# A change to a kernel

A Trainium2 kernel in Tile. Each change is traced through the code before it is run; then its result is given, and at the end why.

## The inputs

From the reference program:

~~~python
D_MODEL = 1024
BATCH = 1
SEQ = 256
DEPTH = 1
MOBA_HEAD_DIM = 64
MOBA_HEADS = (D_MODEL // 2) // MOBA_HEAD_DIM
MOBA_WIDTH = MOBA_HEADS * MOBA_HEAD_DIM
MOBA_BLOCK = 256
MOBA_TOPK = 3
Q_BLOCK = 128
GLA_HEADS = 4
GLA_VAL_DIM = (D_MODEL // 2) // GLA_HEADS
GLA_KEY_DIM = GLA_VAL_DIM // 2
GLA_VWIDTH = GLA_HEADS * GLA_VAL_DIM
GLA_KWIDTH = GLA_HEADS * GLA_KEY_DIM
GLA_GATE_RANK = 16
GLA_GATE_TAU = 16.0
GLA_CHUNK = 64
MIX_WIDTH = MOBA_WIDTH + GLA_VWIDTH
IN_COLS = 3 * MOBA_WIDTH + 2 * GLA_KWIDTH + 2 * GLA_VWIDTH + GLA_GATE_RANK
D_FF = 256 * ((8 * D_MODEL // 3 + 255) // 256)
CONV_WIDTH = 3
ROPE_THETA = 10000.0
EPS = 1e-6
MIX_WIDTH_2 = 256
CONV_K = 3
GMLP_GROUPS = 4
GMLP_CHUNK = 128
HEAD_DIM = 64
SB_HEADS = MIX_WIDTH_2 // HEAD_DIM
FOX_HEADS = MIX_WIDTH_2 // HEAD_DIM
N_BRANCH = 4
FFN_HIDDEN = -(-8 * D_MODEL // (3 * 256)) * 256
N_IN = sum(IN_SPLIT_SIZES)
_drawn_inputs = setup_inputs
def setup_inputs(seed=0):
    out = dict(first_inputs(seed))
    for name, value in second_inputs(seed + 1).items():
        if name != "x":
            out[name + "_2"] = value
    return out
def setup_inputs(seed=0):
    import zlib
    import numpy as np
    out = dict(_drawn_inputs(seed))
    spreads = {}
    factors = {'gla_norm_g': 4.744,
     'ffn_norm_g': 3.013,
     'conv_b': 3.082,
     'gmlp_ln_g_2': 5.066,
     'gmlp_ln_b_2': 22.05,
     'fox_q_norm_g_2': 7.994,
     'fox_k_norm_g_2': 8.0,
     'b_spatial_2': 2.783,
     'norm_ffn_g_2': 2.798}
    for name, (base, spread) in spreads.items():
        noise = np.random.default_rng([zlib.crc32(name.encode()), seed]).standard_normal(out[name].shape)
        drawn = base * np.exp(spread * noise) if base else spread * noise
        out[name] = __import__('jax').numpy.asarray(drawn.astype(out[name].dtype))
    for name, factor in factors.items():
        out[name] = (out[name] * factor).astype(out[name].dtype)
    return out
~~~

## The kernel

This version passes the check below. Parts that the changes do not touch are left out, as marked.

~~~python
from contextlib import ExitStack
import numpy as np
import concourse.bass as bass
import concourse.tile as tile
from concourse import mybir
from concourse._compat import with_exitstack
F32 = mybir.dt.float32
F32R = mybir.dt.float32r
BF = mybir.dt.bfloat16
I32 = mybir.dt.int32
AF = mybir.ActivationFunctionType
ALU = mybir.AluOpType
AX = mybir.AxisListType
PSUM = bass.MemoryType.PSUM
D, T, FF = 1024, 256, 2816
KD, KF = D // 128, FF // 128
EPS = 1e-6
NEG = -1.0e30
CHUNK = 64
AHEAD = 4
WARM = 14
LEVELS = (1, 2, 4, 8, 16, 32)
N_PIECES = 12 + 4 + 22 + 11 + 11 + 16 + 4 + 4 + 22 + 11
_SM = {}
_n = 0
for _name, _w in (("g_attn", 8), ("g_ffn", 8), ("g_fin", 8), ("g_mix", 8), ("g_ffn2", 8),
                  ("w_glr", 128), ("g_gla", 4), ("conv_w", 132), ("conv_b", 44), ("conv2", 6), ("ln_g", 256),
                  ("ln_b", 256), ("b_s", 256), ("fq_g", 1), ("fk_g", 1), ("f_b", 1),
                  ("w_s", 512), ("w_f", 32)):
    _SM[_name] = (_n, _w)
    _n += _w
SM_W = _n
SM_FIRST = 40
_CS = {}
# ... lines 35 to 39 left out
CS_W = _n
@with_exitstack
def block_kernel(ctx: ExitStack, tc: tile.TileContext, xT, wst, sm_d, cs_d, lv_d, gup_d, out, dbg=None):
    nc = tc.nc
    V, S, G, PE = nc.vector, nc.scalar, nc.gpsimd, nc.tensor
    dbg = dbg or {}
    def pool(name, bufs, **kw):
        return tc.tile_pool(name=name, bufs=bufs, reuse_waits="tile", **kw)
    const = ctx.enter_context(tc.tile_pool(name="const", bufs=1))
    raws = ctx.enter_context(tc.tile_pool(name="raws", bufs=3))
    parts = ctx.enter_context(tc.tile_pool(name="parts", bufs=5))
    resid = ctx.enter_context(tc.tile_pool(name="resid", bufs=1))
    mmp = ctx.enter_context(tc.tile_pool(name="mmp", bufs=4, space=PSUM))
    atp = ctx.enter_context(tc.tile_pool(name="atp", bufs=4, space=PSUM))
    def mm_tile():
        return mmp.tile([128, 512], F32, name="mm", tag="mm")
    def at_tile():
        return atp.tile([128, 512], F32, name="at", tag="at")
    def f32(ap):
        return ap.bitcast(F32)
    X = resid.tile([128, KD, T], F32, name="X")
    sm = const.tile([128, SM_W], F32, name="sm")
    cs = const.tile([128, CS_W], F32, name="cs")
    lv = const.tile([128, len(LEVELS), 64], I32, name="lv")
    gup = const.tile([17, 256], F32, name="gup")
    nc.scalar.dma_start(out=sm[:, :SM_FIRST], in_=sm_d[:, :SM_FIRST])
    def load_x(a, b):
        nc.sync.dma_start(out=X[:, a:b, :], in_=xT[:, a:b, :])
    def late_loads():
        nc.sync.dma_start(out=cs, in_=cs_d)
        nc.sync.dma_start(out=sm[:, SM_FIRST:], in_=sm_d[:, SM_FIRST:])
        nc.sync.dma_start(out=lv, in_=lv_d)
        nc.sync.dma_start(out=gup, in_=gup_d)
    def par(name):
        o, w = _SM[name]
        return sm[:, o:o + w]
    def cst(name):
        o, w = _CS[name]
        return cs[:, o:o + w]
    ident = cst("ident")
    ones = const.tile([128, 128], F32, name="ones")
    V.memset(ones, 1.0)
    warm = const.tile([128, 1], F32, name="warm")
# ... lines 83 to 86 left out
    nones = const.tile([128, 128], F32, name="nones")
    V.memset(nones, -1.0)
    class Stream:
        def __init__(self):
            self.loaded, self.split, self.used = 0, 0, 0
            self.raw, self.hl = {}, {}
        def load_to(self, n, first=False):
            while self.loaded < min(n, N_PIECES):
                i = self.loaded
                self.raw[i] = raws.tile([128, 2048], F32, name="raw", tag="raw")
                if first:
                    for c in (0, 512):
                        nc.sync.dma_start(out=self.raw[i][:, c:c + 512], in_=wst[i][:, c:c + 512])
# ... lines 100 to 105 left out
        def split_to(self, n):
            while self.split < min(n, 2 * N_PIECES):
                i, h = divmod(self.split, 2)
                self.load_to(i + 3)
                hi = parts.tile([128, 1024], F32R, name="hi", tag="hi")
                lo = parts.tile([128, 1024], F32R, name="lo", tag="lo")
# ... lines 112 to 118 left out
        def tiles(self, n=1):
            h, t = divmod(self.used, 8)
            assert t + n <= 8
            self.split_to(h + AHEAD)
            self.used += n
            self.hl.pop(h - 1, None)
            hi, lo = self.hl[h]
            return hi[:, t * 128:(t + n) * 128], lo[:, t * 128:(t + n) * 128]
    st = Stream()
    load_x(0, 1)
    st.load_to(1, first=True)
    st.load_to(2)
    late_loads()
    identb = const.tile([128, 128], BF, name="identb")
    V.tensor_copy(identb, ident)
    causalb = const.tile([128, 128], BF, name="causalb")
    V.tensor_copy(causalb, cst("causal"))
    def mm3(ps, lh, ll, rh, rl, start, stop, **kw):
        PE.matmul(ps, lh, rh, start=start, stop=False, **kw)
        PE.matmul(ps, lh, rl, start=False, stop=False, **kw)
        PE.matmul(ps, ll, rh, start=False, stop=stop, **kw)
    def fm(ps, xh, xl, ks, start=True, stop=True, **kw):
        ks = list(ks)
        for n, k in enumerate(ks):
            wh, wl = st.tiles()
            mm3(ps, wh, wl, xh[:, k, :], xl[:, k, :], start and n == 0, stop and n == len(ks) - 1, **kw)
    def fm_pair(ps, xh, xl):
        for n, (a, k) in enumerate([(a, k) for a in range(2) for k in range(KD - 1)] + [(0, KD - 1), (1, KD - 1)]):
            wh, wl = st.tiles()
            mm3(ps[:, a * T:(a + 1) * T], wh, wl, xh[:, k, :], xl[:, k, :], n == 0, k == KD - 1,
                skip_group_check=True)
    def tm(dests, xh, xl):
        ws = [st.tiles(2) for _ in range(KD)]
        for i, ps in enumerate(dests):
            t = slice(i * 128, (i + 1) * 128)
            for k, (wh, wl) in enumerate(ws):
                mm3(ps, xh[:, k, t], xl[:, k, t], wh, wl, k == 0, k == KD - 1)
    def split_from(h, l, src):
        S.copy(h, src)
        V.tensor_tensor(l, src, f32(h), op=ALU.subtract)
    def bcast(cols, n, width, wk):
        b = wk.tile([128, n, width], F32, name="bc", tag="bc", bufs=2)
        V.tensor_copy(b, cols[:, :, None].to_broadcast([128, n, width]))
        return b.rearrange("p n w -> p (n w)")
    def rstd_cols(ssq, n, scale, wk):
        v, r, t = (wk.tile([128, n], F32, name=m, tag=m, bufs=4) for m in ("rv", "rc", "rt"))
        V.tensor_scalar(v, ssq, scale, EPS, op0=ALU.mult, op1=ALU.add)
        S.activation(r, v, AF.Sqrt)
        V.reciprocal(r, r)
        V.tensor_tensor(t, r, r, op=ALU.mult)
        V.tensor_tensor(t, t, v, op=ALU.mult)
        V.tensor_scalar(t, t, -0.5, 1.5, op0=ALU.mult, op1=ALU.add)
        V.tensor_tensor(r, r, t, op=ALU.mult)
        return r
    def token_sums(rows):
        ps = at_tile()
        for i in range(2):
            PE.matmul(ps[:, i:i + 1], rows[:, i * 128:(i + 1) * 128], ones[:, 0:1], start=True, stop=True)
        return ps[:, 0:2]
    def spread(r, wk):
        pb = at_tile()
        for i in range(2):
            b = bcast(r[:, i:i + 1], 1, 128, wk)
            PE.matmul(pb[:, i * 128:(i + 1) * 128], b, ident, start=True, stop=True)
        rb = wk.tile([128, T], F32, name="rb", tag="rb", bufs=2)
        S.copy(rb, pb[:, :T])
        return rb
    class SumSq:
        def __init__(self, wk, tag):
            self.wk, self.n = wk, 0
            self.s = wk.tile([128, T], F32, name="ss" + tag, tag="ss" + tag, bufs=1)
        def add(self, src, scale=1.0):
            if self.n == 0:
                S.activation(self.s, src, AF.Square, scale=scale)
            else:
                q = self.wk.tile([128, T], F32, name="sq", tag="sq", bufs=3)
                S.activation(q, src, AF.Square, scale=scale)
                G.tensor_tensor(self.s, self.s, q, op=ALU.add)
            self.n += 1
    def scaled(k, g, xh, xl):
        S.activation(xh[:, k, :], X[:, k, :], AF.Identity, scale=g[:, k:k + 1])
        V.scalar_tensor_tensor(xl[:, k, :], X[:, k, :], g[:, k:k + 1], f32(xh[:, k, :]), op0=ALU.mult,
                               op1=ALU.subtract)
    def normed(rb, g, xh, xl, wk):
        for k in range(KD):
            t = wk.tile([128, T], F32, name="xt", tag="xt", bufs=3)
            V.tensor_tensor(t, X[:, k, :], rb, op=ALU.mult)
            S.activation(xh[:, k, :], t, AF.Identity, scale=g[:, k:k + 1])
            V.scalar_tensor_tensor(xl[:, k, :], t, g[:, k:k + 1], f32(xh[:, k, :]), op0=ALU.mult,
                                   op1=ALU.subtract)
    bigs = ctx.enter_context(tc.tile_pool(name="bigs", bufs=1))
    def new_x():
        return (bigs.tile([128, KD, T], F32R, name="xh", tag="xh"), bigs.tile([128, KD, T], F32R, name="xl", tag="xl"))
    def new_y():
        return (bigs.tile([128, KD, T], F32R, name="yh", tag="yh"), bigs.tile([128, KD, T], F32R, name="yl", tag="yl"))
    nwk = ctx.enter_context(tc.tile_pool(name="nwk", bufs=1))
    bg = []
    def pump(n=1):
        for _ in range(n):
            for g in list(bg):
                try:
                    next(g)
                    break
                except StopIteration:
                    bg.remove(g)
    def drain(*gs):
        for g in (gs or list(bg)):
            for _ in g:
                pass
            if g in bg:
                bg.remove(g)
    def log_sig(z, wk, tag, shape, n=2):
        a = wk.tile(shape, F32, name=tag, tag=tag, bufs=n)
        S.activation(a, z, AF.Abs)
        S.activation(a, a, AF.Exp, scale=-1.0)
        S.activation(a, a, AF.Ln, bias=1.0)
        return a
    def softmax_pv(scs, pts, scale, wk, vs_, done):
        Ps = []
        for hd in range(2):
            sc = scs[hd]
            mx = wk.tile([128, 2], F32, name="mx", tag="mx", bufs=4)
            V.tensor_reduce(mx[:, 0:1], sc[:, 0:128], axis=AX.X, op=ALU.max)
            V.tensor_reduce(mx[:, 1:2], sc[:, 128:384], axis=AX.X, op=ALU.max)
            V.tensor_scalar(mx, mx, -scale, None, op0=ALU.mult)
            P = wk.tile([128, 384], F32, name="P", tag="P", bufs=3)
            sums = wk.tile([128, 2], F32, name="sums", tag="sums", bufs=4)
            for i, c in ((0, slice(0, 128)), (1, slice(128, 384))):
                S.activation(P[:, c], sc[:, c], AF.Exp, bias=mx[:, i:i + 1], scale=scale, accum_out=sums[:, i:i + 1])
            V.reciprocal(sums, sums)
            for i, c in ((0, slice(0, 128)), (1, slice(128, 384))):
                if hd:
                    V.tensor_scalar(P[:, c], P[:, c], sums[:, i:i + 1], None, op0=ALU.mult)
                else:
                    S.activation(P[:, c], P[:, c], AF.Copy, scale=sums[:, i:i + 1])
            Ps.append(P)
            yield
        PTs = []
        for hd in range(2):
            for j in range(3):
                PE.transpose(pts[hd][:, j * 128:(j + 1) * 128], Ps[hd][:, j * 128:(j + 1) * 128], ident)
            PT = wk.tile([128, 384], F32, name="PT", tag="PT", bufs=3)
            S.copy(PT, pts[hd][:, 0:384])
            PTs.append(PT)
            yield
        po = pts[0]
        for hd in range(2):
            o = po[hd * 64:(hd + 1) * 64, :T]
            PE.matmul(o, vs_[hd][0], PTs[hd][:, 0:256], start=True, stop=False, skip_group_check=True)
            PE.matmul(o[:, 128:256], vs_[hd][1], PTs[hd][:, 256:384], start=False, stop=True, skip_group_check=True)
        yield
        done(po[:, :T])
        yield
    class Boundary:
        def __init__(self, g, sums=None):
            self.g = g
            self.h, self.l = new_y()
            self.ss = SumSq(nwk, "a")
            self.s2, self.g2 = (SumSq(nwk, "b"), sums) if sums is not None else (None, None)
        def add(self, d, ps):
            V.tensor_tensor(X[:, d, :], X[:, d, :], ps, op=ALU.add)
            scaled(d, self.g, self.h, self.l)
            self.ss.add(X[:, d, :])
            if self.s2 is not None:
                self.s2.add(X[:, d, :], scale=self.g2[:, d:d + 1])
        def finish(self):
            r = rstd_cols(token_sums(self.ss.s), 2, 1.0 / D, nwk)
            self.r1 = r
            if self.s2 is not None:
                rr = nwk.tile([128, 2], F32, name="rr")
                V.tensor_tensor(rr, r, r, op=ALU.mult)
                V.tensor_tensor(rr, rr, token_sums(self.s2.s), op=ALU.mult)
                r2 = rstd_cols(rr, 2, 1.0 / D, nwk)
                r = nwk.tile([128, 2], F32, name="r12")
                V.tensor_tensor(r, self.r1, r2, op=ALU.mult)
            self.r = r
            self.rb = spread(r, nwk)
        def normed(self):
            self.xh, self.xl = new_x()
            normed(self.rb, self.g, self.xh, self.xl, nwk)
    with pool("first", 1) as wk:
        ss = SumSq(nwk, "a")
        xh, xl = new_x()
        for k in range(KD):
            scaled(k, par("g_attn"), xh, xl)
            if k == 0:
                st.split_to(1)
        for k in range(KD):
            ss.add(X[:, k, :])
        gqk = wk.tile([128, 4, T], F32, name="gqk", tag="u4")
        gq, gk = gqk[:, 0:2], gqk[:, 2:4]
        pss = []
        for n in range(2):
            pss.append(mm_tile())
            if n == 0:
                fm_pair(pss[-1], xh, xl)
                r = rstd_cols(token_sums(ss.s), 2, 1.0 / D, nwk)
                rb = spread(r, nwk)
            else:
                for j in range(2):
                    fm(pss[-1][:, j * T:(j + 1) * T], xh, xl, range(KD))
        rbb = rb[:, None, :].to_broadcast([128, 2, T])
        V.scalar_tensor_tensor(gq, pss[0].rearrange("p (a t) -> p a t", a=2), 0.125, rbb, op0=ALU.mult, op1=ALU.mult)
        V.tensor_tensor(gk, pss[1].rearrange("p (a t) -> p a t", a=2), rbb, op=ALU.mult)
        yh, yl = new_y()
        cosr = wk.tile([128, T], F32, name="cosr")
        sinr = wk.tile([128, T], F32, name="sinr")
        V.tensor_tensor(cosr, cst("cos"), rb, op=ALU.mult)
        V.tensor_tensor(sinr, cst("sin"), rb, op=ALU.mult)
        wgh = wk.tile([128, 128], F32R, name="wgh")
        wgl = wk.tile([128, 128], F32R, name="wgl")
        split_from(wgh, wgl, par("w_glr"))
        pg = at_tile()
        for k in range(KD):
            mm3(pg[:16, :T], wgh[:, k * 16:(k + 1) * 16], wgl[:, k * 16:(k + 1) * 16], xh[:, k, :], xl[:, k, :],
                k == 0, k == KD - 1)
        glr = wk.tile([17, T], F32, name="glr")
        V.memset(glr, 1.0)
        V.tensor_tensor(glr[:16], pg[:16, :T], rb[:16], op=ALU.mult)
        AT = wk.tile([128, 2, 4, 128], F32, name="AT")
        OFF = wk.tile([128, 4, 128], F32, name="OFF")
        gv = wk.tile([128, 2, 512], F32, name="gv")
        sg = wk.tile([128, 4, T], F32, name="sg")
        Gc = wk.tile([128, 2, T], F32, name="Gc")
        def gla():
            la = wk.tile([128, 2, 256], F32, name="la", tag="E", bufs=2)
            pz = at_tile()
            for i in range(2):
                PE.matmul(pz[:, i * 256:(i + 1) * 256], glr[:, i * 128:(i + 1) * 128], gup, start=True, stop=True)
            pzv = pz.rearrange("p (i f) -> p i f", i=2)
            l1 = log_sig(pzv, wk, "Dl", [128, 2, 256])
            V.scalar_tensor_tensor(la, pzv, 0.0, l1, op0=ALU.min, op1=ALU.subtract)
            yield
            pG = at_tile()
            for a in range(2):
                for i in range(2):
                    PE.matmul(pG[:, a * 256 + i * 128:a * 256 + (i + 1) * 128], la[:, i, a * 128:(a + 1) * 128],
                              cst("tri16"), start=True, stop=True)
            S.copy(Gc.rearrange("p a t -> p (a t)"), pG)
            yield
            gf, qf, kf = (t.rearrange("p a t -> p (a t)") for t in (Gc, gq, gk))
            qk = wk.tile([128, 512], F32, name="qk", tag="Kl", bufs=2)
            V.tensor_tensor(qk, qf, kf, op=ALU.mult)
# ... lines 362 to 366 left out
            dg = wk.tile([128, 8], F32, name="dg")
# ... lines 368 to 371 left out
            Qb = [wk.tile([128, 2, 2, 2, 64], F32, name=f"Qb{n}") for n in range(2)]
            for q_ in Qb:
                G.memset(q_, 0.0)
            for n, h in enumerate(LEVELS):
                Dl = wk.tile([128, 512], F32, name="Dl", tag="Dl", bufs=2)
# ... lines 377 to 381 left out
                E = wk.tile([128, 512], F32, name="E", tag="E", bufs=2)
                S.activation(E, Dl, AF.Exp)
                Kl = wk.tile([128, 512], F32, name="Kl", tag="Kl", bufs=2)
                G.tensor_tensor(Kl, kf, E, op=ALU.mult)
                qv, ev = (t.rearrange("p (x n two h) -> p x n two h", x=4, two=2, h=h) for t in (qf, E))
                Q = Qb[n % 2]
# ... lines 388 to 396 left out
                        PE.matmul(pmv[:, i, a, :], Kl[:, a * 256 + i * 128:a * 256 + (i + 1) * 128],
                                  Q[:, a, i].rearrange("p e u -> p (e u)"), start=True, stop=True)
                yield
                o = AT.rearrange("p i e (n two h) -> p (i e) n two h", two=2, h=h)[:, :, :, 1, :]
                V.copy_predicated(o, lv[:, n, None, :].to_broadcast([128, 8, 64]).rearrange(
                    "p e (n h) -> p e n h", h=h), pm.rearrange("p (e n h) -> p e n h", e=8, h=h))
                yield
            gc = Gc.rearrange("p a (i c t) -> p (a i) c t", i=2, c=2)
            last = gc[:, :, 0, 63:64]
            Dl = wk.tile([128, 512], F32, name="Dl", tag="Dl", bufs=2)
            dc = Dl.rearrange("p (x c t) -> p x c t", c=2, t=64)
            V.tensor_tensor(dc[:, :, 0, :], last.to_broadcast([128, 4, 64]), gc[:, :, 0, :], op=ALU.subtract)
            V.tensor_copy(dc[:, :, 1, :], gc[:, :, 1, :])
            E = wk.tile([128, 512], F32, name="E", tag="E", bufs=2)
            S.activation(E, Dl, AF.Exp)
            ec = E.rearrange("p (x c t) -> p x c t", c=2, t=64)
            kc, qc = (t.rearrange("p a (i c t) -> p (a i) c t", i=2, c=2) for t in (gk, gq))
            Kl = wk.tile([128, 512], F32, name="Kl", tag="Kl", bufs=2)
            kl = Kl.rearrange("p (x t) -> p x t", t=128)[:, :, :64]
            V.tensor_tensor(kl, kc[:, :, 0, :], ec[:, :, 0, :], op=ALU.mult)
            Q = Qb[0]
            for hd in range(2):
                rows = slice(hd * 64, (hd + 1) * 64)
                V.tensor_tensor(Q[rows, :, :, hd, :].rearrange("p a i t -> p (a i) t"), qc[rows, :, 1, :],
                                ec[rows, :, 1, :], op=ALU.mult)
            yield
            pm = at_tile()
            pmv = pm.rearrange("p (i a u) -> p i a u", i=2, a=2)
            for i in range(2):
                for a in range(2):
                    PE.matmul(pmv[:64, i, a, :], kl[:, a * 2 + i, :], Q[:, a, i].rearrange("p e u -> p (e u)"),
                              start=True, stop=True)
            yield
            S.copy(AT.rearrange("p i e t -> p (i e) t")[:64, :, 64:], pm[:64].rearrange("p (e u) -> p e u", e=8))
            ga = Gc.rearrange("p a (c t) -> p a c t", c=4)
            lasts = ga[:, :, :, 63:64]
            l01 = wk.tile([128, 2, 1], F32, name="l01")
            V.tensor_tensor(l01, lasts[:, :, 0, :], lasts[:, :, 1, :], op=ALU.add)
            Dl = wk.tile([128, 512], F32, name="Dl", tag="Dl", bufs=2)
            d4 = Dl.rearrange("p (a c t) -> p a c t", a=2, c=4)
            V.tensor_tensor(d4[:, :, 0, :], l01.to_broadcast([128, 2, 64]), ga[:, :, 0, :], op=ALU.subtract)
            V.tensor_tensor(d4[:, :, 1, :], lasts[:, :, 1, :].to_broadcast([128, 2, 64]), ga[:, :, 1, :],
                            op=ALU.subtract)
            V.tensor_copy(d4[:, :, 2, :], ga[:, :, 2, :])
            V.tensor_tensor(d4[:, :, 3, :], lasts[:, :, 2, :].to_broadcast([128, 2, 64]), ga[:, :, 3, :], op=ALU.add)
            E = wk.tile([128, 512], F32, name="E", tag="E", bufs=2)
            S.activation(E, Dl, AF.Exp)
            e2 = E.rearrange("p (a t) -> p a t", a=2)
            Kl = wk.tile([128, 512], F32, name="Kl", tag="Kl", bufs=2)
            k2 = Kl.rearrange("p (a t) -> p a t", a=2)[:, :, :128]
            V.tensor_tensor(k2, gk[:, :, :128], e2[:, :, :128], op=ALU.mult)
            Q2 = wk.tile([128, 2, 2, 128], F32, name="Q2")
            G.memset(Q2, 0.0)
            for hd in range(2):
                rows = slice(hd * 64, (hd + 1) * 64)
                V.tensor_tensor(Q2[rows, :, hd, :], gq[rows, :, 128:], e2[rows, :, 128:], op=ALU.mult)
            yield
            pm = at_tile()
            for a in range(2):
                PE.matmul(pm[:, a * 256:(a + 1) * 256], k2[:, a, :], Q2[:, a].rearrange("p e t -> p (e t)"),
                          start=True, stop=True)
            S.copy(OFF.rearrange("p e t -> p (e t)"), pm)
            yield
        def gla_out():
            oT = wk.tile([128, 4, T], F32, name="oT", tag="u4")
            ssq = at_tile()
            for e2_ in range(2):
                po = at_tile()
                for e in (2 * e2_, 2 * e2_ + 1):
                    o = po[:, (e % 2) * 256:(e % 2 + 1) * 256]
                    v = slice(e * 128, (e + 1) * 128)
                    PE.matmul(o[:, :128], gv[:, 0, v], AT[:, 0, e, :], start=True, stop=True)
                    PE.matmul(o[:, 128:], gv[:, 0, v], OFF[:, e, :], start=True, stop=False)
                    PE.matmul(o[:, 128:], gv[:, 1, v], AT[:, 1, e, :], start=False, stop=True)
                yield
                dst = oT[:, 2 * e2_:2 * e2_ + 2, :].rearrange("p e t -> p (e t)")
                S.copy(dst, po)
                sq = wk.tile([128, 512], F32, name="osq", tag="E", bufs=2)
                S.activation(sq, po, AF.Square)
                yield
                for e in (2 * e2_, 2 * e2_ + 1):
                    for i in range(2):
                        PE.matmul(ssq[:, e * 2 + i:e * 2 + i + 1],
                                  sq[:, (e % 2) * 256 + i * 128:(e % 2) * 256 + (i + 1) * 128], ones[:, 0:1],
                                  start=True, stop=True)
                yield
            r = rstd_cols(ssq[:, :8], 8, 1.0 / 128, wk)
            S.activation(sg, sg, AF.Silu)
            for e2_ in range(2):
                pb = at_tile()
                for n in range(4):
                    c = e2_ * 4 + n
                    b = bcast(r[:, c:c + 1], 1, 128, wk)
                    PE.matmul(pb[:, n * 128:(n + 1) * 128], b, ident, start=True, stop=True)
                yield
                o = oT[:, 2 * e2_:2 * e2_ + 2, :].rearrange("p e t -> p (e t)")
                V.tensor_tensor(o, o, pb, op=ALU.mult)
                for e in (2 * e2_, 2 * e2_ + 1):
                    V.scalar_tensor_tensor(oT[:, e, :], oT[:, e, :], par("g_gla")[:, e:e + 1], sg[:, e, :],
                                           op0=ALU.mult, op1=ALU.mult)
                    split_from(yh[:, 4 + e, :], yl[:, 4 + e, :], oT[:, e, :])
                yield
        qb = wk.tile([128, 4, 2, T], F32, name="qb")
        kT = wk.tile([128, 4, T], F32, name="kT")
        mv = wk.tile([128, 2, 512], F32, name="mv")
        def rotary(ps, a, is_q):
            p, b, c = (wk.tile([128, T], F32, name=n, tag=n, bufs=2) for n in ("rop", "rob", "roc"))
            S.copy(p, ps[:, :T])
            for o, i in ((0, 64), (64, 0)):
                V.tensor_tensor(b[o:o + 64, :], p[i:i + 64, :], sinr[i:i + 64, :], op=ALU.mult)
            G.tensor_tensor(c, p, cosr, op=ALU.mult)
            if is_q:
                G.tensor_tensor(c, c, b, op=ALU.add)
                for hd in range(2):
                    S.activation(qb[:, a, hd, :], c, AF.Copy, scale=cst("rhead")[:, hd:hd + 1])
            else:
                G.tensor_tensor(kT[:, a, :], c, b, op=ALU.add)
        def moba(a):
            pss = []
            for hd in range(2):
                ps = at_tile()
                for i, c, n in ((0, 0, 128), (1, 128, 256)):
                    PE.matmul(ps[:, c:c + n], qb[:, a, hd, i * 128:(i + 1) * 128], kT[:, a, :n],
                              start=True, stop=False, skip_group_check=True)
                    PE.matmul(ps[:, c + n - 128:c + n], identb, causalb, start=False, stop=True,
                              skip_group_check=True)
                pss.append(ps)
            yield
            vs_ = []
            for hd in range(2):
                v = slice((2 * a + hd) * 64, (2 * a + hd + 1) * 64)
                vs_.append((mv[:, 0, v], mv[:, 1, v]))
            yield from softmax_pv(pss, pss, 0.125, wk, vs_, lambda p: split_from(yh[:, a, :], yl[:, a, :], p))
        def values_into(dst):
            for c in range(2):
                ps = mm_tile()
                tm([ps[:, :256], ps[:, 256:]], xh, xl)
                for i in range(2):
                    S.activation(dst[:, i, c * 256:(c + 1) * 256], ps[:, i * 256:(i + 1) * 256], AF.Copy,
                                 scale=r[:, i:i + 1])
                pump(4)
        g_gla = gla()
        bg.append(g_gla)
        values_into(mv)
        g_moba = [moba(a) for a in range(4)]
        for a in range(4):
            for is_q in (True, False):
                ps = mm_tile()
                fm(ps[:, :T], xh, xl, range(KD))
                rotary(ps, a, is_q)
                pump(2)
            bg.append(g_moba[a])
        values_into(gv)
        drain(g_gla)
        g_go = gla_out()
        bg.append(g_go)
        for e in range(4):
            ps = mm_tile()
            fm(ps[:, :T], xh, xl, range(KD))
            V.tensor_tensor(sg[:, e, :], ps[:, :T], rb, op=ALU.mult)
            pump(3)
        drain(*g_moba)
        if "ya" in dbg:
            drain(g_go)
            for k in range(KD):
                t = wk.tile([128, T], F32, name="dbgt")
                V.tensor_tensor(t, f32(yh[:, k, :]), f32(yl[:, k, :]), op=ALU.add)
                nc.sync.dma_start(out=dbg["ya"][:, k, :], in_=t)
        accs = [mm_tile() for _ in range(4)]
        for half in range(2):
            for d in range(KD):
                a = accs[d // 2]
                fm(a[:, (d % 2) * T:(d % 2 + 1) * T], yh, yl, range(4 * half, 4 * half + 4),
                   start=(half == 0 and d % 2 == 0), stop=(half == 1), skip_group_check=True)
                if half and d % 2:
                    if d == 1:
                        nb_ = Boundary(par("g_ffn"))
                    for e in (d - 1, d):
                        nb_.add(e, a[:, (e % 2) * T:(e % 2 + 1) * T])
                pump(2)
            drain(g_go)
    if "x1" in dbg:
        nc.sync.dma_start(out=dbg["x1"], in_=X)
    def gated_ffn(nb, emit, finish):
        with pool("ffn", 1) as wk:
            hh = wk.tile([128, KF, T], F32R, name="hh")
            hl = wk.tile([128, KF, T], F32R, name="hl")
            held = []
            def hidden(ps, j):
                split_from(hh[:, j, :], hl[:, j, :], emit(ps, j, wk))
            for j in range(KF):
                ps = mm_tile()
                if j == 0:
                    fm_pair(ps, nb.h, nb.l)
                    nb.finish()
                    nb.normed()
                else:
                    x = (nb.h, nb.l) if j < 2 else (nb.xh, nb.xl)
                    for half in range(2):
                        fm(ps[:, half * T:(half + 1) * T], *x, range(KD))
                if j < 2:
                    t = wk.tile([128, 2, T], F32, name="held", tag="held", bufs=2)
                    V.tensor_tensor(t, ps.rearrange("p (a t) -> p a t", a=2),
                                    nb.rb[:, None, :].to_broadcast([128, 2, T]), op=ALU.mult)
                    hidden(t.rearrange("p a t -> p (a t)"), j)
                else:
                    hidden(ps, j)
            for d in range(KD):
                ps = mm_tile()
                fm(ps[:, :T], hh, hl, range(KF))
                finish(d, ps[:, :T], wk)
    def conv_emit(ps, j, wk):
        w = par("conv_w").rearrange("p (j t) -> p j t", t=3)
        b = par("conv_b")
        c = []
        for half in range(2):
            n = half * KF + j
            p = ps[:, half * T:(half + 1) * T]
            t = wk.tile([128, T], F32, name="cv", tag="cv", bufs=4)
            S.activation(t, p, AF.Identity, bias=b[:, n:n + 1], scale=w[:, n, 2:3])
            V.scalar_tensor_tensor(t[:, 1:], p[:, :T - 1], w[:, n, 1:2], t[:, 1:], op0=ALU.mult, op1=ALU.add)
            V.scalar_tensor_tensor(t[:, 2:], p[:, :T - 2], w[:, n, 0:1], t[:, 2:], op0=ALU.mult, op1=ALU.add)
            c.append(t)
        S.activation(c[0], c[0], AF.Silu)
        V.tensor_tensor(c[0], c[0], c[1], op=ALU.mult)
        return c[0]
    ggm = const.tile([128, KD], F32, name="ggm")
    V.tensor_tensor(ggm, par("g_fin"), par("g_mix"), op=ALU.mult)
    holder = []
    def first_end(d, ps, wk):
        if not holder:
            holder.append(Boundary(ggm, par("g_fin")))
        holder[0].add(d, ps)
    gated_ffn(nb_, conv_emit, first_end)
    nb_ = holder[0]
    with pool("second", 1) as wk:
        yh, yl = new_x()
        fr = [wk.tile([128, 2, T], F32, name="fr", tag="t2", bufs=4) for _ in range(2)]
        pss = []
        for n in range(2):
            pss.append(mm_tile())
            if n == 0:
                fm_pair(pss[-1], nb_.h, nb_.l)
                nb_.finish()
            else:
                for j in range(2):
                    fm(pss[-1][:, j * T:(j + 1) * T], nb_.h, nb_.l, range(KD))
        for n, ps in enumerate(pss):
            V.tensor_tensor(fr[n], ps.rearrange("p (a t) -> p a t", a=2),
                            nb_.rb[:, None, :].to_broadcast([128, 2, T]), op=ALU.mult)
        xh, xl, rb, r = nb_.h, nb_.l, nb_.rb, nb_.r
        rbb = rb[:, None, :].to_broadcast([128, 2, T])
        rsq = wk.tile([128, T], F32, name="rsq")
        V.tensor_tensor(rsq, rb, rb, op=ALU.mult)
        ws = wk.tile([128, 4, 128], F32, name="ws")
        G.affine_select(out=ws, in_=par("w_s").rearrange("p (g t) -> p g t", g=4), pattern=[[0, 4], [1, 128]],
                        compare_op=ALU.is_ge, fill=0.0, base=0, channel_multiplier=-1)
        wfh = wk.tile([128, 32], F32R, name="wfh")
        wfl = wk.tile([128, 32], F32R, name="wfl")
        split_from(wfh, wfl, par("w_f"))
        pf = at_tile()
        for k in range(KD):
            mm3(pf[:4, :T], wfh[:, k * 4:(k + 1) * 4], wfl[:, k * 4:(k + 1) * 4], xh[:, k, :], xl[:, k, :],
                k == 0, k == KD - 1)
        zf = wk.tile([4, T], F32, name="zf")
        V.tensor_tensor(zf, pf[:4, :T], rb[:4], op=ALU.mult)
        V.tensor_scalar(zf, zf, par("f_b")[:4], None, op0=ALU.add)
        l1 = log_sig(zf, wk, "lzf", [4, T], 1)
        V.scalar_tensor_tensor(zf, zf, 0.0, l1, op0=ALU.min, op1=ALU.subtract)
# ... lines 666 to 668 left out
        lf = wk.tile([128, 2, 4], F32, name="lf")
        V.tensor_copy(lf.rearrange("p i h -> p (i h)"), pl[:, :8])
        lfb = wk.tile([128, 2, 4, 128], F32, name="lfb")
# ... lines 672 to 677 left out
        Fq = wk.tile([128, 8], F32, name="Fq")
        V.tensor_copy(Fq, pF[:, :8])
        def proj():
            ps = mm_tile()
            for j in range(2):
                fm(ps[:, j * T:(j + 1) * T], xh, xl, range(KD))
                pump(2)
            return ps.rearrange("p (c t) -> p c t", c=2)
        q4 = wk.tile([128, 2, 2, 2, T], F32, name="q4", tag="u8a")
        G.memset(q4, 0.0)
        qf, qs = q4[:, 0], q4[:, 1]
        kv4 = wk.tile([128, 4, 2, T], F32, name="kv4", tag="u8b")
        kfx, ks, vfx, vs = (kv4[:, n] for n in range(4))
        def head_norm(src, g, dst, scale, bd):
            sq = wk.tile([128, 512], F32, name="hsq", tag="hsq", bufs=1)
# ... lines 693 to 707 left out
            gs = wk.tile([128, 1], F32, name="gs", tag="gs", bufs=2)
# ... lines 709 to 717 left out
        def fox(a):
            pss, lgs, vs_ = [], [], []
            for hd in range(2):
                e = 2 * a + hd
                ps = at_tile()
                for i, c, n in ((0, 0, 128), (1, 128, 256)):
# ... lines 724 to 732 left out
                    PE.matmul(ps[:, c + n - 128:c + n], identb, causalb, start=False, stop=True,
                              skip_group_check=True)
                pss.append(ps)
                yield
                lg = wk.tile([128, 384], F32, name="lg", tag="lg", bufs=2)
                V.tensor_scalar(lg[:, :128], ps[:, :128], Fq[:, e:e + 1], None, op0=ALU.add)
                V.tensor_scalar(lg[:, 128:], ps[:, 128:384], Fq[:, 4 + e:5 + e], None, op0=ALU.add)
                lgs.append(lg)
                v = slice(e * 64, (e + 1) * 64)
                vs_.append((vfx[:, 0, v], vfx[:, 1, v]))
                yield
            yield from softmax_pv(lgs, pss, 1.0, wk, vs_, lambda p: split_from(yh[:, 6 + a, :], yl[:, 6 + a, :], p))
        def stick(a):
            strict = cst("strict")[:, None, :].to_broadcast([128, 2, 128])
            if True:
# ... lines 748 to 751 left out
                w0 = wk.tile([128, 2, 256], F32, name="w0", tag="w0", bufs=1)
                w1 = wk.tile([128, 2, 128], F32, name="w1", tag="w1", bufs=1)
                n0 = wk.tile([128, 2, 256], F32, name="n0", tag="n0", bufs=1)
                n1 = wk.tile([128, 2, 128], F32, name="n1", tag="n1", bufs=1)
# ... lines 756 to 783 left out
                yield
                split_from(yh[:, 4 + a, :], yl[:, 4 + a, :], po[:, :T])
                yield
        def spatial(u, vt):
            ln_g, ln_b = par("ln_g"), par("ln_b")
            S.activation(vt, vt, AF.Gelu_apprx_tanh)
            S.activation(u, u, AF.Gelu_apprx_tanh)
            yield
            mv_ = wk.tile([128, 2, 2], F32, name="mv_")
            for i in range(2):
                bn = wk.tile([128, 6], F32, name="bn", tag="bn", bufs=2)
# ... lines 795 to 803 left out
            yield
            bs = par("b_s").rearrange("p (c t) -> p c t", c=2)
            for c in range(2):
                pm = at_tile()
# ... lines 808 to 813 left out
                t = wk.tile([128, 2, 128], F32, name="mx2", tag="mx2", bufs=2)
# ... lines 815 to 817 left out
                V.tensor_tensor(tf, tf, u[:, c, :], op=ALU.mult)
                split_from(yh[:, 2 + c, :], yl[:, 2 + c, :], tf)
                yield
        bg.append(head_norm(fr[0], par("fq_g"), qf, 0.125, True))
        bg.append(head_norm(fr[1], par("fk_g"), kfx, 1.0, False))
        def values(dst):
            ps = mm_tile()
            tm([ps[:, :256], ps[:, 256:]], xh, xl)
            for i in range(2):
                S.activation(dst[:, i, :], ps[:, i * 256:(i + 1) * 256], AF.Copy, scale=r[:, i:i + 1])
            pump(4)
        values(vfx)
        bg.extend([fox(0), fox(1)])
        ps = proj()
        for hd in range(2):
# ... lines 833 to 835 left out
        V.tensor_tensor(ks, ps, rbb, op=ALU.mult)
        values(vs)
        bg.extend([stick(0), stick(1)])
        w3 = par("conv2").rearrange("p (c t) -> p c t", t=3)
        ps = proj()
        cc = wk.tile([128, 2, T], F32, name="cc", tag="t2", bufs=4)
        V.tensor_tensor(cc, ps, rsq[:, None, :].to_broadcast([128, 2, T]), op=ALU.mult)
        ps = proj()
        V.tensor_tensor(cc, cc, ps, op=ALU.mult)
        cy = wk.tile([128, 2, T], F32, name="cy", tag="t2", bufs=4)
# ... lines 846 to 852 left out
        V.tensor_tensor(cy, cy, ps, op=ALU.mult)
        split_from(yh[:, 0:2, :], yl[:, 0:2, :], cy)
        vt = wk.tile([128, 2, T], F32, name="vt", tag="t2", bufs=4)
        values(vt)
        ps = proj()
        u = wk.tile([128, 2, T], F32, name="u", tag="t2", bufs=4)
        V.tensor_tensor(u, ps, rbb, op=ALU.mult)
        bg.append(spatial(u, vt))
        rb1 = spread(nb_.r1, nwk)
        for k in range(KD):
            V.scalar_tensor_tensor(X[:, k, :], X[:, k, :], par("g_fin")[:, k:k + 1], rb1, op0=ALU.mult, op1=ALU.mult)
        if "x2" in dbg:
            nc.sync.dma_start(out=dbg["x2"], in_=X)
        mh = wk.tile([128, KD, T], F32R, name="mh", tag="u8a")
        ml = wk.tile([128, KD, T], F32R, name="ml", tag="u8b")
        gates = {}
        def gate(d):
            gates[d] = wk.tile([128, 4, T], F32, name="gate", tag="gate", bufs=4)
            for n2 in range(2):
                ps = proj()
                g = gates[d][:, 2 * n2:2 * n2 + 2, :]
                V.tensor_tensor(g, ps, rbb, op=ALU.mult)
        def branch(d):
            g = gates.pop(d)
            S.activation(g, g, AF.Sigmoid)
            for n2 in range(2):
                ps = mm_tile()
                for n in (2 * n2, 2 * n2 + 1):
                    fm(ps[:, (n % 2) * T:(n % 2 + 1) * T], yh, yl, (2 * n, 2 * n + 1))
                t = g[:, 2 * n2:2 * n2 + 2, :]
                V.tensor_tensor(t, t, ps.rearrange("p (c t) -> p c t", c=2), op=ALU.mult)
            V.tensor_tensor(g[:, 0:2, :], g[:, 0:2, :], g[:, 2:4, :], op=ALU.add)
            V.tensor_tensor(g[:, 0, :], g[:, 0, :], g[:, 1, :], op=ALU.add)
            split_from(mh[:, d, :], ml[:, d, :], g[:, 0, :])
        LAG = 3
        for d in range(LAG):
            gate(d)
        drain()
        if "yb" in dbg:
            for k in range(KD):
                t = wk.tile([128, T], F32, name="dbgt")
                V.tensor_tensor(t, f32(yh[:, k, :]), f32(yl[:, k, :]), op=ALU.add)
                nc.sync.dma_start(out=dbg["yb"][:, k, :], in_=t)
        for d in range(KD):
# ... lines 897 to 899 left out
        for d in range(KD):
            ps = mm_tile()
            fm(ps[:, :T], mh, ml, range(KD))
            if d == 0:
                nb_ = Boundary(par("g_ffn2"))
            nb_.add(d, ps[:, :T])
    if "x3" in dbg:
        nc.sync.dma_start(out=dbg["x3"], in_=X)
    def swiglu_emit(ps, j, wk):
        t = wk.tile([128, T], F32, name="cv", tag="cv", bufs=4)
        S.activation(t, ps[:, :T], AF.Silu)
        V.tensor_tensor(t, t, ps[:, T:], op=ALU.mult)
        return t
    def second_end(d, ps, wk):
        V.tensor_tensor(X[:, d, :], X[:, d, :], ps, op=ALU.add)
        nc.sync.dma_start(out=out[:, d, :], in_=X[:, d, :])
    gated_ffn(nb_, swiglu_emit, second_end)
    assert st.used == 16 * N_PIECES, st.used
def _constants():
    c = np.zeros((128, CS_W), np.float32)
    def put(name, a):
        o, w = _CS[name]
        c[:, o:o + w] = a
# ... lines 923 to 943 left out
def _tiles(w):
    k, n = w.shape
    return w.reshape(k // 128, 128, n // 128, 128).transpose(2, 0, 1, 3)
def _pieces(t):
    t = t.reshape(-1, 16, 128, 128)
    return t.transpose(0, 2, 1, 3).reshape(-1, 128, 2048)
def _first(t):
    t = t.reshape(-1, 8, 128, 128)
    a, b = t[0], t[1]
    return np.concatenate([a[:7], b[:7], a[7:], b[7:], t[2:].reshape(-1, 128, 128)])
def _halves(t):
    return t.reshape(8, 8, 128, 2, 2, 32).transpose(0, 1, 2, 4, 3, 5)
def _tokens(w):
    k, n = w.shape
    return w.reshape(k // 128, 128, n // 256, 256).transpose(2, 1, 0, 3).reshape(-1, 128, 2048)
def _rows(v):
    return v.reshape(-1, 128).T
def _layout(i):
    i = {k: np.asarray(v) for k, v in i.items()}
    sm = np.zeros((128, SM_W), np.float32)
    def put(name, a):
        o, w = _SM[name]
        sm[:, o:o + w] = a
    w = i["w_in"][0]
    w2 = i["w_in_2"][0]
    put("g_attn", _rows(i["attn_norm_g"][0]))
    put("g_ffn", _rows(i["ffn_norm_g"][0]))
    put("g_fin", _rows(i["final_norm_g"]))
    put("g_mix", _rows(i["norm_mix_g_2"][0]))
    put("g_ffn2", _rows(i["norm_ffn_g_2"][0]))
    put("g_gla", i["gla_norm_g"][0].T)
    put("conv_w", i["conv_w"][0].reshape(3, 44, 128).transpose(2, 1, 0).reshape(128, 132))
    put("conv_b", _rows(i["conv_b"][0]))
# ... lines 977 to 981 left out
    put("fq_g", np.tile(i["fox_q_norm_g_2"][0], 2)[:, None])
    put("fk_g", np.tile(i["fox_k_norm_g_2"][0], 2)[:, None])
# ... lines 984 to 987 left out
    def cols(m, a, n):
        return m[:, a:a + n]
    up, fin = i["w_ffn_up"][0], i["w_ffn_in_2"][0]
    def paired(m):
        t = _tiles(m).reshape(2, KF, KD, 128, 128)
        return t.transpose(1, 0, 2, 3, 4)
# ... lines 994 to 1002 left out
    for d in range(lag):
        seq.append(g[d])
    for d in range(8):
        if d + lag < 8:
            seq.append(g[d + lag])
        seq.append(b[d])
    parts = [
        _pieces(_first(_tiles(cols(w, 1536, 512)))),
# ... lines 1011 to 1036 left out
def kernel(**inputs):
    import concourse.bacc as _bacc
    from concourse.bass_utils import run_bass_kernel_spmd as _run
    arrays = _layout(inputs)
    nc = _bacc.Bacc("TRN2", target_bir_lowering=False, num_devices=1)
    args = [nc.dram_tensor(n, a.shape, mybir.dt.from_np(a.dtype), kind="ExternalInput").ap() for n, a in arrays.items()]
    o = nc.dram_tensor("out", (128, KD, T), F32, kind="ExternalOutput").ap()
    with tile.TileContext(nc) as tc:
        block_kernel(tc, *args, o)
    r = _run(nc, [arrays], core_ids=[0])
    got = np.asarray(r.results[0]["out"])
    return np.ascontiguousarray(got.transpose(1, 0, 2).reshape(D, T).T)[None]
~~~

## The check

Each version is built for the chip and then run in the instruction-level simulator with its race detector on. The run must end, and the outputs must be finite and agree with the reference within bounds. A version can fail by a data race, a semaphore race, a deadlock, NaN or inf, wrong values, a read of memory that it has not written, or a refusal by the build. The simulator fills memory that was never written with NaN and refuses most reads of bytes that still belong to an earlier tile. Tile gives a tile its slot at its first write; tiles of one tag take their slots in the order in which the code first writes them, while other ready work may be reordered; a deadlock over slots is found when the kernel is built. The race detector takes semaphore waits and drains, with what follows from them, as order. Queue order serves between TensorE's matmuls and transposes, except in the row-tile case below; on another engine it does not order a compute instruction's write after an earlier compute instruction's read, whatever the distance. It also counts as data races, when nothing orders them, two engines on one PSUM bank and 32-partition quadrant, reads included; two matmuls from different row tiles of one tiling mode into one bank and quadrant; and two Pool instructions in which different Q7 cores both read or both write the same 16 partitions, the cores being counted from each operand's start partition. A wait on an engine's compute instruction covers its earlier compute instructions. Most reads of SBUF or PSUM bytes last written under another tensor's name are refused, padding included.

## Change 1, to the kernel above

~~~diff
--- before.py
+++ after.py
@@ -270,9 +270,9 @@
         done(po[:, :T])
         yield
     class Boundary:
-        def __init__(self, g, sums=None):
-            self.g = g
-            self.h, self.l = new_y()
+        def __init__(self, g, sums=None, first=None, then=None):
+            self.g, self.then = g, then or new_x
+            self.h, self.l = (first or new_y)()
             self.ss = SumSq(nwk, "a")
             self.s2, self.g2 = (SumSq(nwk, "b"), sums) if sums is not None else (None, None)
         def add(self, d, ps):
@@ -294,7 +294,7 @@
             self.r = r
             self.rb = spread(r, nwk)
         def normed(self):
-            self.xh, self.xl = new_x()
+            self.xh, self.xl = self.then()
             normed(self.rb, self.g, self.xh, self.xl, nwk)
     with pool("first", 1) as wk:
         ss = SumSq(nwk, "a")
@@ -549,7 +549,7 @@
         values_into(gv)
         drain(g_gla)
         g_go = gla_out()
-        bg.append(g_go)
+        bg.insert(0, g_go)
         for e in range(4):
             ps = mm_tile()
             fm(ps[:, :T], xh, xl, range(KD))
@@ -570,7 +570,7 @@
                    start=(half == 0 and d % 2 == 0), stop=(half == 1), skip_group_check=True)
                 if half and d % 2:
                     if d == 1:
-                        nb_ = Boundary(par("g_ffn"))
+                        nb_ = Boundary(par("g_ffn"), first=new_x, then=new_y)
                     for e in (d - 1, d):
                         nb_.add(e, a[:, (e % 2) * T:(e % 2 + 1) * T])
                 pump(2)
~~~

### Trace

1. The hunks in order.
 - `Boundary.__init__`: adds `first` and `then`. `self.h, self.l` come from `first or new_y`, and `self.then` is kept. It touches tags `xh`, `xl`, `yh`, `yl` of `bigs`, one slot each.
 - `normed`: takes its pair from `self.then()`.
 - `bg.insert(0, g_go)`: `g_go` goes ahead of the waiting `moba` generators. It touches the emission order of `gla_out`, hence `at` banks, tags `E`, `u4`, `bc`, and `sg`.
 - The first `Boundary` now has `first=new_x, then=new_y`.

2. Tag `xh`/`xl` under the new arguments. Who still reads the old pair when `nb_.add(0, ...)` first writes the new one? The last old readers are the `fm(ps[:, :T], xh, xl, range(KD))` matmuls of the `sg` loop, written before `accs`. The output projection reads `yh, yl`. The old x pair therefore has no reader written after the new pair's first write, and the slot wait closes.

3. Tag `yh`/`yl`. `normed` takes `new_y` in `gated_ffn` at `j == 0`. The old y readers are the projections into `accs`, all written earlier. At `first_end(0)`, the default `Boundary` takes `new_y` again. Its predecessor `nb.xh` is read by up projections `j` = 2 to 21, all written before `fm(ps[:, :T], hh, hl, range(KF))`. This closes too.

4. The second block. `yh, yl = new_x()` succeeds the first `Boundary`'s h/l, last read at `j` = 1. The `g_ffn2` `Boundary` uses the defaults: `new_y` follows the gate readers, and `new_x` in `normed` follows the `branch` readers. Shapes and dtypes match: both helpers give `[128, KD, T]` in `F32R`. No new storage is needed.

5. How `pump` serves the list. `for g in list(bg)` calls `next(g)` and breaks on success, so only the first live generator advances, one step per count. After `drain(g_gla)`, `g_gla` is no longer in the list, so `g_go` at index 0 receives every step until it ends.

6. The `at` banks. Could a half-run `moba` hold two of the four banks and block `g_go`? `gla_out` holds `ssq` and takes one `po` at a time. The suspended `softmax_pv` asks for no further `at_tile`, because its `pts` are its `pss`. Its remaining instructions depend on nothing in `gla_out`, so banks can be freed by ready work. No cycle appears.

7. The inputs of `g_go`. `AT` and `OFF` were written by `gla`, which is drained, and `gv` by `values_into(gv)`. `oT` shares tag `u4` with `gqk`, whose readers are all in `gla`. These close. One input remains: `sg`. Is it complete when `S.activation(sg, sg, AF.Silu)` is issued?

8. The `e` loop by hand. Each trip writes `sg[:, e, :]` and then calls `pump(3)`.
 - e = 0: `sg[:, 0]` is written. Steps 1, 2, 3 are the three yields of `e2_` = 0: the `po` matmuls; copy and `osq`; the `ssq` matmuls.
 - e = 1: `sg[:, 1]` is written. Steps 4, 5, 6 are the same for `e2_` = 1.
 - e = 2: `sg[:, 2]` is written. Step 7 leaves the first loop, runs `rstd_cols`, then `S.activation(sg, sg, AF.Silu)` over all `[128, 4, T]`, and yields after the `pb` matmuls. Steps 8 and 9 finish `e2_` = 0 and start `e2_` = 1.
 - e = 3: only here is `sg[:, 3, :]` written.

 The Silu thus reads 256 columns on 128 partitions that nothing has written.

9. Could scheduling put the e = 3 write first? `V.tensor_tensor(sg[:, e, :], ps[:, :T], rb, op=ALU.mult)` at e = 3 is traced after the Silu. It overwrites bytes that the Silu reads and writes, so tracked dependencies hold it behind the Silu. No earlier writer of `sg` exists: `sg = wk.tile([128, 4, T], F32, name="sg")` is only a declaration. The unwritten read is present on every schedule.

10. Did the earlier order avoid this? `moba` yields seven times: 1 + 2 + 2 + 1 + 1. Four give 28 steps. Before the `e` loop there are 8 + 16 + 8 = 32 pump steps, and the printed `gla` uses at least 18, leaving at most 14 for `moba`. At least 14 `moba` steps remained against 12 pumps, so an appended `g_go` did not start inside this loop.

11. What follows the read. Step 10, at e = 3, uses `sg[:, 3]` after the raw write, so head 3's gate lacks its Silu. The values would then be wrong and finite. That fault is real, but it is met later than the read in step 7.

12. Weighing. The buffer swap holds. The moved generator makes the Silu read the last quarter of `sg` before its only writer, certainly and first. The later wrong gate ranks second, and NaN arising from the unwritten fill is a consequence of the same read. The forecast is a refused read of never-written memory.

Verdict before the run: it reads memory that it has not written, or goes out of bounds (chance of passing: 3 in 100).

### Result

The version read memory that it had not written, or went out of bounds.

~~~text
RuntimeError: Attempt to read data for sbuf tensor sg_370 (id: 63) accessed memory that's partially uninitialized
~~~

## Trying a fix

Step 8 found this fault: the message's `sg_370` is the `sg` whose quarter e = 3 is unwritten at the whole-tile Silu; `id: 63` names no extent. A repair can tie each quarter's Silu to its own write, leaving `bg.insert(0, g_go)` alone.

~~~diff
--- before.py
+++ after.py
@@ -482,5 +482,4 @@
                 yield
             r = rstd_cols(ssq[:, :8], 8, 1.0 / 128, wk)
-            S.activation(sg, sg, AF.Silu)
             for e2_ in range(2):
                 pb = at_tile()
@@ -555,4 +554,5 @@
             fm(ps[:, :T], xh, xl, range(KD))
             V.tensor_tensor(sg[:, e, :], ps[:, :T], rb, op=ALU.mult)
+            S.activation(sg[:, e, :], sg[:, e, :], AF.Silu)
             pump(3)
         drain(*g_moba)
~~~

Each quarter is written and gated before `pump(3)`. Generator step 8, at e = 2, uses quarters 0 and 1; step 10, at e = 3, uses 2 and 3, both ready. The Silu is elementwise, so values hold, and no tile is added. The margin is one step. A hidden fault in the x/y swap or in the `at` banks remains possible, but the counted readers and banks make it unlikely. Chance of passing: 88 in 100.

The patched version passed the check.

The run confirms that quarter-wise Silus let the early `g_go` pass the check (not run on a chip). The patch cures the fault, keeps the whole change and gives up only the single Silu call for four. By the code, a Silu of `sg[:, e, :]` just before each `V.scalar_tensor_tensor` in `gla_out` would also serve (not run). The buffer swap was not tested alone.

## Why change 1 failed

The deciding rule, that a read must follow a write of the same bytes, is the check's; the order comes from the code. In the original passing kernel `bg.append(g_go)` protected the Silu, because unfinished `moba` steps stood ahead of it. By the code a chip would be harmed too (not run): the raw e = 3 write comes after the Silu, so head 3 is gated without it.

The trace in hindsight. Step 8 decided it: 3 + 3 yields, three pumps per trip, then the Silu on trip e = 2. Step 10 also holds: 32 pump steps less at least 18 printed `gla` yields leave at most 14 of 28 `moba` steps done, so at least 14 stood ahead of 12 pumps. It needs only a lower bound on `gla`, whose left-out lines could add yields but not remove any. Step 9's "No earlier writer of `sg` exists" is true only of the last quarter: trips e = 0 to 2 had written the other three. Step 11's second fault is absent from the patched version, where each quarter's Silu follows its own write. That version keeps the buffer swap and the early `g_go`, and its pass agrees with steps 2 to 4 and 6 in the simulator.

To carry over. When a background generator is moved ahead in a pump list, count its yields against the pump calls, and check that each read comes after the writes of all the bytes it reads: a whole-tile read must come after the last slice write that fills the tile, and a slice read only after the write of its own slice.
